# A change to a kernel

A Trainium2 kernel in Tile. Each change is traced through the code before it is run; then its result is given, and at the end why.

## The inputs

From the reference program:

~~~python
D_MODEL = 1024
BATCH = 1
SEQ = 256
DEPTH = 1
N_MIXERS = 2
EPS = 1e-6
ATT_Q_HEADS = 16
ATT_KV_HEADS = 4
ATT_GROUP = ATT_Q_HEADS // ATT_KV_HEADS
ATT_HEAD_DIM = 64
WINDOW = 128
ATT_BLOCK = 128
REL_BUCKETS = 32
REL_MAX_DIST = 128
RET_HEADS = 4
RET_QK_DIM = D_MODEL // RET_HEADS
RET_V_DIM = 2 * RET_QK_DIM
RET_CHUNK = 128
ROPE_BASE = 10000.0
FFN_HIDDEN = -(-8 * D_MODEL // (3 * 256)) * 256
DEPTH_2 = 2
GRID_W = 64
CTX_LEN = 256
LN_EPS = 1e-5
HEAD_DIM = 64
N_HEADS_A = D_MODEL // (2 * HEAD_DIM)
V_DIM = 2 * HEAD_DIM
QK_W = N_HEADS_A * 2 * HEAD_DIM
V_W = N_HEADS_A * V_DIM
ATTN_OUT = V_W
ATTN_SCALE = HEAD_DIM ** -0.5
Q_BLOCK = 128
ROPE_AXIS_PAIRS = HEAD_DIM // 4
CHUNK = 128
SGU_GROUPS = 4
SGU_W = D_MODEL // 2
SGU_GC = SGU_W // SGU_GROUPS
AB_IN = 2 * QK_W + V_W + 2 * SGU_W
AB_OUT = ATTN_OUT + SGU_W
AB_SPLITS = [QK_W, 2 * QK_W, 2 * QK_W + V_W, 2 * QK_W + V_W + SGU_W]
POOL_WINDOWS = (2, 4, 8, 16)
N_POOL_GROUPS = len(POOL_WINDOWS)
P_HEADS = 8
def setup_inputs(seed=0):
    out = dict(first_inputs(seed))
    for name, value in second_inputs(seed + 1).items():
        if name != "x":
            out[name + "_2"] = value
    return out
def setup_inputs(seed=0):
    import zlib
    import numpy as np
    out = dict(_drawn_inputs(seed))
    spreads = {}
    factors = {'att_sink': 64.0,
     'mix_norm_pre': 3.535,
     'mix_norm_post': 2.702,
     'ffn_norm_post': 3.246,
     'ada_b_2': 2.995,
     'diff_lam_2': 5.476,
     'diff_norm_g_2': 23.652,
     'sgu_ln_g_2': 22.225,
     'sgu_ln_b_2': 45.488,
     'sgu_b_2': 7.431,
     'pool_scale_2': 4.878}
    for name, (base, spread) in spreads.items():
        noise = np.random.default_rng([zlib.crc32(name.encode()), seed]).standard_normal(out[name].shape)
        drawn = base * np.exp(spread * noise) if base else spread * noise
        out[name] = __import__('jax').numpy.asarray(drawn.astype(out[name].dtype))
    for name, factor in factors.items():
        out[name] = (out[name] * factor).astype(out[name].dtype)
    return out
~~~

## The kernel

This version passes the check below. Parts that the changes do not touch are left out, as marked.

~~~python
# ... lines 1 to 3 stand in the diff
import concourse.bass as bass
import concourse.tile as tile
from concourse import mybir
from concourse._compat import with_exitstack
F32 = mybir.dt.float32
F32R = mybir.dt.float32r
F16 = mybir.dt.float16
I32 = mybir.dt.int32
U32 = mybir.dt.uint32
AF = mybir.ActivationFunctionType
OP = mybir.AluOpType
AX = mybir.AxisListType.X
P = 128
D = 1024
KD = 8
NTOK = 256
FFT = 22
EPS = 1e-6
LN_EPS = 1e-5
ALPHA = 4.0 ** 0.25
LAM_INIT = 0.8 - 0.6 * math.exp(-0.3 * 0)
NEG = -3.0e38
GSC = 16384.0
PAIRS = [(a, 16 // (a + 1)) for a in range(16)]
NCAND = sum(n for _, n in PAIRS)
C_MPRE, C_MPOST, C_FPRE, C_FPOST = 0, 8, 16, 24
C_AB1, C_CC, C_AB2 = 32, 80, 88
C_LNG, C_LNB = 184, 216
C_DNG, C_SGUB, C_PSC = 248, 249, 253
NCOLS = 261
K_ID, K_REV, K_COS, K_SIN, K_CAND = 0, 128, 256, 384, 512
NK = 512 + 64
LOOK = 2
class _Weights:
    def __init__(self, plan, load, split):
        self.plan, self.load, self.split = plan, load, split
        self.raw, self.parts = {}, {}
        self.loaded = self.done = self.used = 0
    def load_to(self, n):
        while self.loaded < min(n, len(self.plan)):
            self.raw[self.loaded] = self.load(self.plan[self.loaded][1])
            self.loaded += 1
    def split_to(self, n):
        while self.done < min(n, len(self.plan)):
            self.load_to(self.done + 1)
            r = self.raw.pop(self.done)
            self.parts[self.done] = self.split(r, self.plan[self.done][2])
            self.done += 1
            self.load_to(self.done + LOOK)
    def ahead(self, n):
        self.split_to(self.used + n)
    def use(self, key, look=LOOK):
        assert self.plan[self.used][0] == key, (self.plan[self.used][0], key)
        self.split_to(self.used + 1 + look)
        w = self.parts.pop(self.used)
        self.used += 1
        return w
def _plan(t):
    p = [(("q", j), t["att_q"][j], None) for j in range(8)]
    p += [(("o", k), t["att_o"][k], "big" if k >= 8 - O_TAIL else None) for k in range(8)]
    for j in range(FFT):
# ... lines 65 to 71 stand in the diff
            p += [(("pi", k), t["pool_in"][k], "pool" if k == 0 else None) for k in range(8)]
            p += [(("pg", k), t["pool_grp"][k], "big") for k in range(2)]
            p += [(("po", k), t["pool_out"][k], BIG[k % 2] if k >= 8 - TAIL else None) for k in range(8)]
        p += [(("wn", li, k), t["wn"][li, k], "pool" if k == 0 else None) for k in range(8)]
        p += [(("wq", li, g), t["wq"][li, g - 8], "pool" if g in Q_POOL else None) for g in range(8, 16)]
        def u(a, b):
            return [(("u", li, e), t["u"][li, e], None) for e in range(a, b)]
        def v(a, b):
            return [(("v", li, e), t["v"][li, e], BIG[e % 2] if e >= P - TAIL else None) for e in range(a, b)]
        p += u(0, 112) + v(0, 16) + u(112, 128) + v(16, 128)
    return p
TAIL = 4
# ... lines 84 to 94 stand in the diff
@with_exitstack
def tile_two_blocks(ctx: ExitStack, tc: tile.TileContext, t: dict, taps=None):
    nc = tc.nc
    ctx.enter_context(nc.allow_non_contiguous_dma(reason="bias table and small rows"))
    taps = taps or {}
    const = ctx.enter_context(tc.tile_pool(name="const", bufs=1))
    p_t4 = ctx.enter_context(tc.tile_pool(name="t4", bufs=4))
    p_raw = ctx.enter_context(tc.tile_pool(name="raw", bufs=5))
    p_hi = ctx.enter_context(tc.tile_pool(name="hi", bufs=3))
    p_lo = ctx.enter_context(tc.tile_pool(name="lo", bufs=3))
    p_h = ctx.enter_context(tc.tile_pool(name="hT", bufs=1))
    p_big = ctx.enter_context(tc.tile_pool(name="big", bufs=7))
    p_s1 = ctx.enter_context(tc.tile_pool(name="s1", bufs=5))
    p_sm = ctx.enter_context(tc.tile_pool(name="sm", bufs=16))
    p_c8 = ctx.enter_context(tc.tile_pool(name="c8", bufs=6))
    p_pk = ctx.enter_context(tc.tile_pool(name="pk", bufs=1))
    ps_mm = ctx.enter_context(tc.tile_pool(name="mm", bufs=8, space=bass.MemoryType.PSUM))
    p_dr = ctx.enter_context(tc.tile_pool(name="dr", bufs=1, space=bass.MemoryType.DRAM))
    ctx.enter_context(tc.manual_schedule())
    adma = nc.scalar.dma_start
    vec, act, pool, pe, dma = nc.vector, nc.scalar, nc.gpsimd, nc.tensor, nc.sync.dma_start
    def tap(name, src, view=None):
        if name in taps:
            dma(out=taps[name] if view is None else view(taps[name]), in_=src)
    def tap_acc(name, acc):
        if name in taps:
            for i in range(4):
                y = s1(512)
                vec.tensor_copy(out=y, in_=acc[i])
                tap(name, y, lambda a, i=i: a[i // 2 * P:i // 2 * P + P, i % 2 * 512:i % 2 * 512 + 512])
    def mm(shape):
        n = int(np.prod(shape[1:]))
        v = ps_mm.tile([P, 512], F32, tag="mm", name="mm")[:, 0:n]
        return v.rearrange("p (a b) -> p a b", b=shape[2]) if len(shape) == 3 else v
    def t4(n=1024, dt=F32):
        b = p_t4.tile([P, 1024], F32, tag="t4", name="t4")
        return (b if dt == F32 else b.bitcast(dt))[:, 0:n]
    def s1(n=256, dt=F32):
        return p_s1.tile([P, 512], dt, tag="s1", name="s1")[:, 0:n]
    def sm(n):
        return p_sm.tile([P, 16], F32, tag="sm", name="sm")[:, 0:n]
    def c8():
        return p_c8.tile([P, 8], F32, tag="c8", name="c8")
    def big(dt=F32):
        return p_big.tile([P, 4096], dt, tag="big", name="big")
    def big_T(dt, n=16):
        b = big(dt).rearrange("p (k n) -> p k n", n=NTOK)
        return [b[:, i * n:(i + 1) * n, :] for i in range(16 // n)]
    def hT_tiles():
        return (p_h.tile([P, KD, NTOK], F32R, tag="hTh", name="hTh"),
                p_h.tile([P, KD, NTOK], F32R, tag="hTl", name="hTl"))
    def chunks_of(x):
        return [x[:, i // 2, (i % 2) * 512:(i % 2) * 512 + 512] for i in range(4)]
    def load(src):
        r = p_raw.tile([P, 1024], F32, tag="raw", name="raw")
        dma(out=r, in_=src)
        return r
    def hilo(src, hi, lo, eng=None):
        act.activation(out=hi, in_=src, func=AF.Copy)
        (eng or vec).tensor_tensor(out=lo, in0=src, in1=hi.bitcast(F32), op=OP.subtract)
    spare = []
    def split(r, eng):
        if eng and "big" in eng:
            if not spare:
                b = big(F32R).rearrange("p (z c) -> p z c", z=4)
                spare.extend([(b[:, 0], b[:, 1]), (b[:, 2], b[:, 3])])
            hi, lo = spare.pop(0)
        else:
            hi = p_hi.tile([P, 1024], F32R, tag="hi", name="hi")
            lo = p_lo.tile([P, 1024], F32R, tag="lo", name="lo")
        hilo(r, hi, lo, pool if eng and "pool" in eng else vec)
        return hi, lo
    W = _Weights(_plan(t), load, split)
    def mm3(out, parts):
        n = len(parts)
        for i, (sh, sl, mh, ml) in enumerate(parts):
            pe.matmul(out, lhsT=sh, rhs=mh, start=(i == 0), stop=False)
            pe.matmul(out, lhsT=sh, rhs=ml, start=False, stop=False)
            pe.matmul(out, lhsT=sl, rhs=mh, start=False, stop=(i == n - 1))
    def gemm_t(out, w, hT):
        wh, wl = [x.rearrange("p (k c) -> p k c", c=P) for x in w]
        mm3(out, [(wh[:, k, :], wl[:, k, :], hT[0][:, k, :], hT[1][:, k, :]) for k in range(KD)])
    def gemm_n(acc, sT, w, first, last, halves=(0, 1)):
        (sh, sl), (wh, wl) = sT, w
        cs = [slice(c * 512, c * 512 + 512) for c in range(2)]
        for hf in halves:
            o = acc[hf * 2:hf * 2 + 2]
            tk = slice(hf * P, hf * P + P)
            for c in range(2):
                pe.matmul(o[c], lhsT=sh[:, tk], rhs=wh[:, cs[c]], start=first, stop=False)
            for c in range(2):
                pe.matmul(o[c], lhsT=sh[:, tk], rhs=wl[:, cs[c]], start=False, stop=False)
            for c in range(2):
                pe.matmul(o[c], lhsT=sl[:, tk], rhs=wh[:, cs[c]], start=False, stop=last)
    def ramp(left, tail):
        if tail < TAIL:
            return LOOK if left > tail else left
        return min(left + NEXT - 1, LOOK + max(0, tail + 4 - left))
    def gemm_rows(acc, sTs, keys, first=True, pumps=0, tail=2):
        n = len(sTs)
        for k in range(n - tail):
            gemm_n(acc, sTs[k], W.use(keys[k], ramp(n - k, tail)), first and k == 0, False)
            pump(pumps)
        return [(sTs[k], W.use(keys[k], ramp(n - k, tail))) for k in range(n - tail, n)]
# ... lines 199 to 219 left out
    def pump(n):
        while n > 0 and pending:
            try:
                next(pending[0])
# ... lines 224 to 229 left out
    def ada(w, row, mod, bcol, chunks, group=8, loaded=None, also=None):
        chunks = list(chunks)
        nxt = None if loaded else load(w[chunks[0]])
        for i, j in enumerate(chunks):
# ... lines 234 to 239 left out
            todo = [(r, row, mod)]
            if also:
                todo.insert(0, (also[2], *also[:2]))
            for o, c, m in todo:
# ... lines 244 to 247 left out
            if j % group == group - 1:
                s = slice(j - group + 1, j + 1)
                for o, c, m in todo:
                    vec.tensor_tensor(out=m[:, s], in0=m[:, s], in1=cols[:, bcol + s.start:bcol + s.stop], op=OP.add)
            yield
    def ada_pe(groups, pieces=None, defer=False):
        todo = [(g, q) for g in groups for q in range(4)]
        got = list(pieces or ())
        last = None
        for i, (g, q) in enumerate(todo):
            while not pieces and len(got) < min(i + 3, len(todo)):
                got.append(load(t["ada1n"][todo[len(got)]]))
# ... lines 260 to 351 left out
    def T_part(bs, fs, q, hf, sc, sh, dst, e1, e2, e3):
        f, tk = fs[q].rearrange("p (a b) -> p a b", b=NTOK), slice(hf * P, hf * P + P)
        for i in range(2):
# ... lines 355 to 357 left out
            elif e1:
# ... lines 359 to 384 left out
    def rms_rows(acc, row, hf):
        r = rms_scale(acc[hf * 2:hf * 2 + 2])
        y = [s1(512) for _ in range(2)]
# ... lines 388 to 435 left out
    def ln_last(acc, tail, grow, X, n, lgrow, lbrow, store):
        st_ = [new_stats() for _ in range(2)]
# ... lines 438 to 464 left out
    def ln_residual(acc, tail, grow, X, n, out, mid=None):
        st_ = [new_stats() for _ in range(2)]
# ... lines 467 to 495 left out
    def affine(X, n, lgrow, lbrow, engines):
        for i, (xc, nn) in enumerate(zip(chunks_of(X), chunks_of(n))):
# ... lines 498 to 528 left out
    W.load_to(W.used + 2)
# ... lines 530 to 553 left out
    acc = [mm([P, 512]) for _ in range(2)]
# ... lines 555 to 571 left out
    def ada_steps(n):
        for _ in range(n):
            next(first)
# ... lines 575 to 601 left out
    W.ahead(1)
    kv_mm(2)
    kv_mm(3)
    W.ahead(2)
    dma(out=kst[:, 256:], in_=t["kst"][:, 256:])
    dma(out=cols[:, C_AB2:], in_=t["cols"][:, C_AB2:])
    biases = [big()[:, 0:8 * 384].rearrange("p (h k) -> p h k", k=384) for _ in range(2)]
    bt = btab[:, :]
    for i in range(2):
        if i:
            W.load_to(W.used + 2)
        dma(out=biases[i], in_=bass.AP(tensor=bt.tensor, offset=bt.offset + 8 * i * 512,
                                       ap=[[1, P], [512, 8], [1, 384]]))
    def q_tile(j):
        b = mm([P, NTOK])
        gemm_t(b, W.use(("q", j), 1), hT)
# ... lines 618 to 635 left out
    def a_scores(j):
        kt, g = j // 4, j % 4
        b = [mm([P, 2, NTOK]) for _ in range(2)]
# ... lines 639 to 690 left out
    def o_tile(k):
        if k == 0:
            acc_o.extend(mm([P, 512]) for _ in range(4))
        gemm_n(acc_o, (oTh[:, k, :], oTl[:, k, :]), W.use(("o", k), 2), k == 0, False)
    for j in range(10):
# ... lines 696 to 704 left out
        W.ahead(1)
# ... lines 706 to 728 left out
    acc = acc_o
# ... lines 730 to 733 left out
    next(more)
# ... lines 735 to 740 left out
    for _ in range(2):
        next(more)
# ... lines 743 to 745 left out
    next(more)
    T_half(bs, N, 0)
    for _ in range(3):
        next(more)
# ... lines 750 to 759 left out
    for _ in more:
        pass
    T_last(bs, fs, out)
    W.ahead(2)
# ... lines 764 to 785 left out
    for j in range(FFT):
        b = mm([P, 2, NTOK])
        gemm_t(b[:, 0, :], W.use(("fi", j, 0)), hT)
# ... lines 789 to 794 left out
        gemm_t(b[:, 1, :], W.use(("fi", j, 1)), hT)
        prev = (j, b)
    ff_post(*prev)
    acc = [mm([P, 512]) for _ in range(4)]
    for k in range(FFT - 4):
# ... lines 800 to 803 left out
        gemm_n(acc, uT[k], W.use(("fo", k)), k == 0, False)
# ... lines 805 to 842 left out
    todo = []
    def do_next():
        if todo:
            todo.pop(0)()
    def ab_evac(gidx, o4):
        q4 = gidx % 2 * 4
        q5 = gidx % 2 * 512
        if gidx < 4:
            dst, off = (qT, 0) if gidx < 2 else (kT, 256)
# ... lines 852 to 859 left out
            todo.extend(steps[i] for i in ((0, 2, 1, 3) if gidx == 1 else range(4)))
            if gidx >= 2:
                todo.append(lambda: [ctx_copy(hf) for hf in range(2)])
                todo.append(lambda: [nat_T(rs[2 + hf], dst[:, q4:q4 + 4, hf * P:hf * P + P]) for hf in range(2)])
        elif gidx < 6:
            todo.insert(0, lambda: [act.activation(out=vA[:, (i + 2) % 4, q5:q5 + 512], in_=o4[i], func=AF.Copy)
                                 for i in range(4)])
        else:
            todo.append(lambda: [act.activation(out=(gu if gidx == 6 else gv)[:, hf, :], in_=o4[hf],
                                                func=AF.Gelu_apprx_tanh) for hf in range(2)])
    def ab_group(gidx, pumps=0, lead=0):
        kvg = 2 <= gidx < 6
        if not kvg:
            do_next()
# ... lines 874 to 884 left out
                    pe.matmul(o, lhsT=s[1][:, k, tk], rhs=wh[:, c], start=False, stop=(k == 7))
        ws = []
        for k2 in range(lead):
            ws.append(W.use(("ab", gidx, k2), 1))
            tile_mm(k2, ws[k2], csrc)
            yield
        o4.update({i: mm([P, 512]) for i in range(2)})
        srcs = [(hT, i, o4[i]) for i in range(2)]
        for k2 in range(4):
            if k2 < lead:
                tile_mm(k2, ws[k2], srcs)
            else:
                tile_mm(k2, W.use(("ab", gidx, k2)), csrc + srcs)
            for _ in range(len(o4) // 2):
                do_next()
            pump(int((k2 + 1) * pumps) - int(k2 * pumps))
            if k2 == 3:
                ab_evac(gidx, o4)
            yield
    def lam_prep():
        lamv = t4(256)
        dma(out=lamv, in_=t["diff_lam"].partition_broadcast(P))
        for i in range(2):
            vec.scalar_tensor_tensor(out=s1(64), in0=lamv[:, i * 128:i * 128 + 64], scalar=1.0,
                                     in1=lamv[:, i * 128 + 64:i * 128 + 128], op0=OP.mult, op1=OP.mult,
                                     accum_out=lam[:, i:i + 1])
        act.activation(out=lam[:, 0:2], in_=lam[:, 0:2], func=AF.Exp)
        vec.tensor_tensor(out=lam[:, 2:3], in0=lam[:, 0:1], in1=lam[:, 1:2], op=OP.subtract)
        vec.tensor_scalar(out=lam[:, 3:4], in0=lam[:, 2:3], scalar1=LAM_INIT, scalar2=-1.0, op0=OP.add, op1=OP.mult)
    iota2 = const.tile([P, P, 2], F16, name="iota2")
    cand16 = const.tile([P, 2, 8, 16], F16, name="cand16")
    rank16 = const.tile([P, 16, 16], F16, name="rank16")
    dng = const.tile([P, 1], F32, name="dng")
    vec.tensor_scalar(out=dng, in0=cols[:, C_DNG:C_DNG + 1], scalar1=1.0 - LAM_INIT, scalar2=None, op0=OP.mult)
    c1 = big_T(F32R)[0]
    cat = {}
    for i in range(4):
        cat[i] = (c1[:, i, :], c1[:, 8 + i, :])
        cat[8 + i] = (c1[:, 4 + i, :], c1[:, 12 + i, :])
    def gate_steps():
        sws = s1(512).rearrange("p (g c) -> p g c", c=P)
        dma(out=sws, in_=t["sgu_w"])
        ln = ccrow
        dma(out=ln, in_=t["sgu_ln"].partition_broadcast(P))
        yield
        for hf in range(2):
            mu, rs = ln_stats(gv[:, hf, :])
            vec.tensor_scalar(out=gv[:, hf, :], in0=gv[:, hf, :], scalar1=mu, scalar2=rs, op0=OP.subtract, op1=OP.mult)
            vec.tensor_tensor(out=gv[:, hf, :], in0=gv[:, hf, :], in1=ln[:, 0:512], op=OP.mult)
            vec.tensor_tensor(out=gv[:, hf, :], in0=gv[:, hf, :], in1=ln[:, 512:1024], op=OP.add)
            yield
        for hf in range(2):
            b = mm([P, 4, P])
            for g in range(4):
                pe.matmul(b[:, g, :], lhsT=sws[:, g, :], rhs=gv[:, hf, g * P:g * P + P], start=True, stop=True)
            for g in range(4):
                vec.scalar_tensor_tensor(out=gu[:, hf, g * P:g * P + P], in0=b[:, g, :],
                                         scalar=cols[:, C_SGUB + g:C_SGUB + g + 1],
                                         in1=gu[:, hf, g * P:g * P + P], op0=OP.add, op1=OP.mult)
            yield
        for g2 in range(2):
            b = mm([P, 2, NTOK])
            for i in range(2):
                g = g2 * 2 + i
                for hf in range(2):
                    pe.transpose(b[:, i, hf * P:hf * P + P], gu[:, hf, g * P:g * P + P], ident)
            s = slice(4 + g2 * 2, 6 + g2 * 2)
            hilo(b, c1[:, s, :], c1[:, 8 + s.start:8 + s.stop, :])
            yield
    hT = hT_tiles()
    groups = [ab_group(gidx, pumps, 2 * (gidx == AB_ORDER[0])) for gidx, pumps in zip(AB_ORDER, AB_PUMPS)]
    gemm_tail(acc, tail, 0)
    gemm_tail(acc, tail, 1)
    yr = rms_rows(acc, prow, 0)
    rms_residual(yr, X, 0)
    next(groups[0])
    bs = T_banks()
    T_half(bs, X, 0)
    yr = rms_rows(acc, prow, 1)
    rms_residual(yr, X, 1)
# ... lines 965 to 976 stand in the diff
            dma(out=iota_f, in_=t["iota"])
    vec.tensor_copy(out=cand16.rearrange("p z j k -> p (z j) k"), in_=cand_c[:, 0:16].unsqueeze(2).to_broadcast([P, 16, 16]))
    vec.tensor_copy(out=rank16, in_=cand_c[:, 16:32].unsqueeze(2).to_broadcast([P, 16, 16]))
    vec.tensor_copy(out=iota2, in_=iota_f.rearrange("p (i n) -> p i n", n=4)[:, :, 0:2])
    while len(todo) > KEEP:
        do_next()
    drain()
    def d_scores(u):
        h, hf = divmod(u, 2)
        e2 = t4()
        e = [e2[:, 0:512], e2[:, 512:1024]]
        ms, bk = [], []
        for m in range(2):
            b = mm([P, 512])
            pr = slice(64 * m, 64 * m + 64)
            pe.matmul(b, lhsT=qT[pr, h, hf * P:hf * P + P], rhs=kT[pr, h, :], start=True, stop=True)
            bk.append(b)
        mx = sm(2)
        for m in range(2):
            vec.tensor_reduce(out=mx[:, m:m + 1], in_=bk[m], axis=AX, op=OP.max)
        vec.tensor_scalar(out=mx, in0=mx, scalar1=-0.125, scalar2=None, op0=OP.mult)
        st["s", u] = e, bk, mx
    def d_exp(u):
        e, bk, mx = st.pop(("s", u))
        dn = sm(2)
        for m in range(2):
            act.activation(out=e[m], in_=bk[m], func=AF.Exp, bias=mx[:, m:m + 1], scale=0.125,
                           accum_out=dn[:, m:m + 1])
        st["e", u] = e, dn
    def d_scale(u):
        e, dn = st.pop(("e", u))
        rc = sm(2)
        vec.reciprocal(out=rc, in_=dn)
        vec.tensor_tensor(out=rc[:, 1:2], in0=rc[:, 1:2], in1=lam[:, 3:4], op=OP.mult)
        act.activation(out=e[1], in_=e[1], func=AF.Copy, scale=rc[:, 1:2])
        st["m", u] = e, rc
    def d_mix(u):
        e, rc = st.pop(("m", u))
        vec.scalar_tensor_tensor(out=e[0], in0=e[0], scalar=rc[:, 0:1], in1=e[1], op0=OP.mult, op1=OP.add)
        st["p", u] = e[0]
    def d_transpose(u):
        p = st.pop(("p", u))
        b = mm([P, 4, P])
        for s in range(4):
            pe.transpose(b[:, s, :], p[:, s * P:s * P + P], ident)
        aT = rp[u % 4].rearrange("p (s q) -> p s q", q=P)
        act.activation(out=aT, in_=b, func=AF.Copy)
        st["t", u] = aT
    def d_values(u):
        h, hf = divmod(u, 2)
        aT = st.pop(("t", u))
        if hf == 0:
            st["o", h] = mm([P, 4, P])
        ob = st["o", h]
        for s in range(4):
            pe.matmul(ob[:, hf, :], lhsT=aT[:, s, :], rhs=vA[:, s, h * P:h * P + P], start=(s == 0), stop=(s == 3))
    def d_squares(h):
        ob = st["o", h]
        ss = sm(2)
        for z in range(2):
            act.activation(out=s1(P), in_=ob[:, z, :], func=AF.Square, accum_out=ss[:, z:z + 1])
        st["q", h] = ss
    def d_rms(h):
        r = sm(2)
        rsqrt(r, st.pop(("q", h)), LN_EPS, 1.0 / P)
        st["r", h] = r
    def d_on(h):
        ob, r = st["o", h], st.pop(("r", h))
        on = s1()
        for z in range(2):
            vec.tensor_scalar(out=on[:, z * P:z * P + P], in0=ob[:, z, :], scalar1=r[:, z:z + 1], scalar2=None,
                              op0=OP.mult)
        st["n", h] = on
    def d_flip(h):
        on = st.pop(("n", h))
        b = st["o", h].rearrange("p a b -> p (a b)")[:, 256:512]
        for z in range(2):
            pe.transpose(b[:, z * P:z * P + P], on[:, z * P:z * P + P], ident)
    def d_out(h):
        b = st.pop(("o", h)).rearrange("p a b -> p (a b)")[:, 256:512]
        f = s1()
        act.activation(out=f, in_=b, func=AF.Copy, scale=dng)
        hilo(f, cat[h][0], cat[h][1])
    def at(u, first, step=2, n=8):
        h, odd = divmod(u - first, step)
        return h if not odd and 0 <= h < n else None
    acc = None
    c2 = big_T(F32R)[0]
# ... lines 1065 to 1080 stand in the diff
            d_scale(u - 1)
        if u < 16:
            d_scores(u)
        if at(u, 7) is not None:
            d_out(at(u, 7))
        if at(u, 6) is not None:
            d_on(at(u, 6))
        if 0 <= u - 1 < 16:
            d_mix(u - 1)
        if 0 <= u - 2 < 16:
            d_transpose(u - 2)
        if 0 <= u - 3 < 16:
            d_values(u - 3)
        if u < 16:
            d_exp(u)
        if at(u, 5) is not None:
            d_rms(at(u, 5))
        for _ in range((2, 2, 1, 1, 1, 1)[u - 16] if u >= 16 else 0):
# ... lines 1099 to 1105 stand in the diff
    tail = gemm_rows(acc, [cat[k] for k in ab_out], [("abo", k) for k in ab_out], False, tail=TAIL)
    def peer(li, hT, zacc, mod, before_a, ada_next, after):
        A = {}
        qhb, scr = big(), big()
        qh = qhb.rearrange("p (g n) -> p g n", n=NTOK)
        sc_ = scr.rearrange("p (s g k) -> p s g k", g=16, k=P)
        keys = []
        for i in range(2):
            kt_ = t4()
            dma(out=kt_, in_=t["keys"][li][:, i * 1024:i * 1024 + 1024])
            keys.append(kt_.rearrange("p (g k) -> p g k", k=P))
        top_t = t4()
        tv = top_t[:, 0:512].rearrange("p (r k) -> p r k", k=16)
        ti = top_t[:, 512:1024].bitcast(U32).rearrange("p (r k) -> p r k", k=16)
        tops = {}
        pk16 = p_pk.tile([P, 2, NTOK // 2, 2, 2], F16, tag="pk16", name="pk16")
        def grp(g):
            return A[g].rearrange("p (i n) -> p i n", n=NTOK)
        def q_group(g):
            b = mm([P, NTOK])
            gemm_t(b, W.use(("wq", li, g)), hT)
            return b
        nat = big()[:, 0:2048].rearrange("p (s d) -> p s d", s=2)
        def q_flip(g):
            b = mm([P, NTOK])
            for hf in range(2):
                pe.transpose(b[:, hf * P:hf * P + P], nat[:, hf, g * P:g * P + P], ident)
            return b
        def q_evac(g, b):
            act.activation(out=qh[:, g, :], in_=b, func=AF.Copy)
        def s_group(g):
            b = mm([P, 2, P])
            for hf in range(2):
                pe.matmul(b[:, hf, :], lhsT=qh[:, g, hf * P:hf * P + P], rhs=keys[g // 8][:, g % 8, :],
                          start=True, stop=True)
            act.activation(out=sc_[:, :, g, :], in_=b, func=AF.Copy)
            fill_q.append((2.1, lambda: top16([(sc_[:, hf, g, :], tv[:, hf * 16 + g, :], ti[:, hf * 16 + g, :])
                                               for hf in range(2)])))
        def top16(rows):
            for o in (0, 8):
                for s, v, i in rows:
                    vec.max(out=v[:, o:o + 8], in_=s)
                for s, v, i in rows:
                    vec.max_index(out=i[:, o:o + 8], in_max=v[:, o:o + 8], in_values=s)
                if o == 0:
                    for s, v, i in rows:
                        vec.match_replace(out=s, in_to_replace=v[:, 0:8], in_values=s, imm_value=NEG)
        cs = qhb[:, 512:512 + 16 * NCAND].rearrange("p (h c) -> p h c", c=NCAND)
        dup = qhb[:, 0:512].bitcast(F16).rearrange("p (z h c d) -> p z h c d", z=2, c=16, d=2)
        pos, over = [qhb[:, o:o + 128].bitcast(F16) for o in (1536, 1664)]
        rk = qhb[:, 1792:2048].bitcast(F16).rearrange("p (z n) -> p z n", z=2)
        scr16 = scr.bitcast(F16)
        i12 = qhb[:, 3072:3584]
        gt = qhb[:, 3584:3840].rearrange("p (h k) -> p h k", k=16)
        def cands():
            tv4 = tv.rearrange("p (h z) k -> p h z k", z=2)
            tops["b"] = t4()
            off = 0
            for a in range(9):
                n = PAIRS[a][1] if a < 8 else 8
                x, y = ((tv4[:, :, 1, 0:n], tv4[:, :, 0, a:a + 1]) if a < 8 else (tv4[:, :, 0, 8:16], tv4[:, :, 1, 0:1]))
                vec.tensor_tensor(out=cs[:, :, off:off + n], in0=x, in1=y.to_broadcast([P, 16, n]), op=OP.add)
                off += n
        def bs_bp():
            b = tops["b"]
            return (b[:, 0:256].rearrange("p (h k) -> p h k", k=16),
                    b[:, 256:512].bitcast(U32).rearrange("p (h k) -> p h k", k=16))
        def best(h):
            bs, bp = bs_bp()
            top16([(cs[:, i, :], bs[:, i, :], bp[:, i, :]) for i in (h, h + 1)])
        def ranks(part):
            ends = scr16[:, 0:4096].rearrange("p (z j h k) -> p z j h k", z=2, j=8, k=16)
            if part == 0:
                vec.tensor_copy(out=dup.rearrange("p z h c d -> p h z c d"), in_=ti.rearrange("p (h z) c -> p h z c", z=2).unsqueeze(4).to_broadcast([P, 16, 2, 16, 2]))
            elif part == 1:
                vec.tensor_copy(out=pos, in_=bs_bp()[1].rearrange("p h k -> p (h k)"))
                vec.tensor_tensor(out=ends[:, 0], in0=pos.rearrange("p (h k) -> p h k", k=16).unsqueeze(1).to_broadcast([P, 8, 16, 16]),
                                  in1=cand16[:, 0].unsqueeze(2).to_broadcast([P, 8, 16, 16]), op=OP.is_ge)
            elif part == 2:
                vec.tensor_tensor(out=ends[:, 1], in0=ends[:, 0], in1=cand16[:, 1].unsqueeze(2).to_broadcast([P, 8, 16, 16]),
# ... lines 1186 to 1299 left out
        def a_tile(e):
            w = W.use(("u", li, e))
# ... lines 1302 to 1314 left out
        def w_pair(e2, room=None):
            w = grp(e2 // 8)[:, (e2 % 8) * 2:(e2 % 8) * 2 + 2, :]
            if room is None:
                wh, wl = [s1(512, F32R).rearrange("p (a n) -> p a n", n=NTOK) for _ in range(2)]
# ... lines 1319 to 1322 left out
        def v_tile(e, nxt=True):
            if ("w", e // 2) not in held:
                w_pair(e // 2)
            w = W.use(("v", li, e), ramp(P - e, TAIL))
# ... lines 1327 to 1332 left out
            if e < P - TAIL:
                gemm_n(acc, sT, w, e == 0, False)
                if e % 2 == 0 and held_next:
                    w_pair(held_next.pop())
                if e == P - TAIL - 1:
# ... lines 1338 to 1342 left out
        for k in range(2, 8):
            gemm_n(zacc, (hT[0][:, k, :], hT[1][:, k, :]), W.use(("wn", li, k)), False, k == 7)
        for i, (c, e) in enumerate(zip(chunks_of(nat), (act, vec, act, vec))):
# ... lines 1346 to 1376 left out
        acc = [mm([P, 512]) for _ in range(4)]
# ... lines 1378 to 1403 left out
    def early_rows(key, hT):
        zacc, held = [], []
        def rows(hf):
            if hf == 0:
                held.extend(W.use(key(k), 1 - k) for k in range(2))
                zacc.extend(mm([P, 512]) for _ in range(4))
            for k in range(2):
                gemm_n(zacc, (hT()[0][:, k, :], hT()[1][:, k, :]), held[k], k == 0, False, (hf,))
        return zacc, rows
    def layer_tail(li, acc, tail, grow, scsh, mod, xn, after, ada_next=None):
# ... lines 1414 to 1418 left out
        W.ahead(2)
# ... lines 1420 to 1422 left out
        acc, xn, grow, tail, out = peer(li, hT, zacc, mod, before_a, ada_next, after)
# ... lines 1424 to 1443 left out
    W.ahead(2)
# ... lines 1445 to 1451 left out
    acc = zacc
# ... lines 1453 to 1459 left out
    mb = [mm([P, 2, NTOK]) for _ in range(4)]
    act.activation(out=zc[2], in_=acc[2], func=AF.Copy)
    vec.tensor_copy(out=zc[3], in_=acc[3])
    W.ahead(5)
# ... lines 1464 to 1482 left out
    for q in range(2):
        wh, wl = [x.rearrange("p (g k e) -> p g k e", k=2, e=NTOK) for x in W.use(("pg", q), 1 - q)]
# ... lines 1485 to 1495 left out
    acc = [mm([P, 512]) for _ in range(4)]
    tail = gemm_rows(acc, [(gTh[:, k, :], gTl[:, k, :]) for k in range(8)], [("po", k) for k in range(8)], tail=TAIL)
# ... lines 1498 to 1506 left out
def _shape_constants():
# ... lines 1508 to 1518 left out
    first = np.cumsum([0] + [n for _, n in PAIRS[:8]])
# ... lines 1520 to 1536 left out
def _layout(i):
# ... lines 1538 to 1559 left out
    out["ab_in"] = i["ab_w_in_2"][0].reshape(4, 2, P, 8, 512).transpose(3, 0, 2, 1, 4).reshape(8, 4, P, 1024)
    out["ab_out"] = i["ab_w_out_2"][0].reshape(12, P, D)
# ... lines 1562 to 1575 left out
def kernel(**inputs):
    import concourse.bacc as bacc
    from concourse.bass_utils import run_bass_kernel_spmd
# ... lines 1579 to 1588 left out
~~~

## The check

Each version is built for the chip and then run in the instruction-level simulator with its race detector on. The run must end, and the outputs must be finite and agree with the reference within bounds. A version can fail by a data race, a semaphore race, a deadlock, NaN or inf, wrong values, a read of memory that it has not written, or a refusal by the build. The simulator fills memory that was never written with NaN and refuses most reads of bytes that still belong to an earlier tile. Tile gives a tile its slot at its first write; tiles of one tag take their slots in the order in which the code first writes them, while other ready work may be reordered; a deadlock over slots is found when the kernel is built.

## Change 1, to the kernel above

~~~diff
--- before.py
+++ after.py
@@ -1,3 +1,4 @@
+import itertools
 import math
 from contextlib import ExitStack
 import numpy as np
@@ -65,7 +66,7 @@
         p += [(("fi", j, z), t["ffn_in"][z * FFT + j], None) for z in range(2)]
     p += [(("fo", k), t["ffn_out"][k], None) for k in range(FFT)]
     for g in AB_ORDER:
-        p += [(("ab", g, k), t["ab_in"][g, k], "pool" if g == AB_ORDER[-1] else None) for k in range(4)]
+        p += [(("ab", g, k), t["ab_in"][g, k], None) for k in range(4)]
     p += [(("abo", k), t["ab_out"][k], BIG[AB_OUT_ORDER.index(k) % 2] if k in AB_OUT_ORDER[-TAIL:] else None) for k in AB_OUT_ORDER]
     for li in range(2):
         if li == 1:
@@ -84,11 +85,11 @@
 NEXT = 3
 O_TAIL = 2
 BIG = ("big", "big")
-AB_PUMPS = (1,) * 7 + (0,)
+AB_PUMPS = (1,) * 5 + (0,) * 3
 KEEP = 2
 ADA_AT = 36
-AB_ORDER = (2, 0, 6, 7, 3, 4, 5, 1)
-AB_OUT_ORDER = (8, 9, 10, 11, 0, 1, 2, 3, 4, 5, 6, 7)
+AB_ORDER = (2, 0, 3, 4, 5, 1, 6, 7)
+AB_OUT_ORDER = (0, 1, 2, 3, 4, 5, 8, 9, 10, 11, 6, 7)
 Q_POOL = (9, 12, 15)
 Q_ORDER = ((8,), (9, 0), (10, 1), (11, 2), (12, 3), (13, 4), (14, 5), (15, 6, 7), ())
 G_STEP = 1.4
@@ -965,12 +966,9 @@
     T_half(bs, X, 1)
     next(groups[0])
     T_out(bs, sc, sh, hT, "ab_hx")
-    for gidx, g in zip(AB_ORDER[:-1], groups):
+    for gidx, g in zip(AB_ORDER[:-3], groups):
         for _ in g:
             pass
-        if gidx == 7:
-            gate = gate_steps()
-            todo.extend([lambda: next(gate, None)] * 7)
         if gidx == 4:
             lam_prep()
             iota_f = t4(512)
@@ -1065,16 +1063,21 @@
     for i in range(4):
         cat[4 + i] = (c2[:, i, :], c2[:, 4 + i, :])
     ab_out = list(AB_OUT_ORDER)
+    beside = itertools.chain(*groups[-3:])
     for u in range(16 + 6):
         if u == 16:
             grow = row_pe(mod2[:, 16:24])
         if u == 7:
             while todo:
                 do_next()
-        if u < 4:
-            next(groups[-1])
-        elif u < 7:
-            do_next()
+        if u == 15:
+            gate = gate_steps()
+            todo.extend([lambda: next(gate, None)] * 7)
+        if u < 16 and u % 4 < 3:
+            next(beside)
+        else:
+            for _ in range(1 if u < 15 else 2):
+                do_next()
         if at(u, 5) is not None:
             d_squares(at(u, 5))
         if 0 <= u - 1 < 16:
@@ -1099,7 +1102,7 @@
             if acc is None:
                 acc = [mm([P, 512]) for _ in range(4)]
             k = ab_out.pop(0)
-            gemm_n(acc, cat[k], W.use(("abo", k), ramp(len(ab_out) + 1, TAIL)), k == 8, False)
+            gemm_n(acc, cat[k], W.use(("abo", k), ramp(len(ab_out) + 1, TAIL)), k == AB_OUT_ORDER[0], False)
         if at(u, 6) is not None:
             d_flip(at(u, 6))
     scsh = ln_fold(0, mod2)
~~~

### Trace

1. The diff, in order.
 - `import itertools`: a name only.
 - `_plan`: the last group's weights lose "pool", so their `lo` is written by `vec`. Tags raw, hi and lo are unchanged.
 - `AB_PUMPS`: five ones, then three zeros.
 - `AB_ORDER` becomes (2,0,3,4,5,1,6,7). `AB_OUT_ORDER` becomes (0,1,2,3,4,5,8,9,10,11,6,7).
 - Main loop: five groups instead of seven, with the gate hook removed.
 - Head loop: `beside` chains groups 1, 6 and 7. The gate is created at u == 15, and the `next`/`do_next` pacing is new. Touched: mm banks, `qT`, `gu`, `gv`, `ccrow`, s1, `c1`.
 - `gemm_n` first flag: `k == AB_OUT_ORDER[0]`.

2. Weight order. `W.use` asserts the plan key. The plan walks `AB_ORDER`, and so does `groups`. `zip(AB_ORDER[:-3], groups)` runs 2,0,3,4,5, and then `groups[-3:]` is 1,6,7. The abo plan and `ab_out` both follow `AB_OUT_ORDER`. No printed `W.use` for another key stands between group 7 and abo. The assert holds.

3. Count of `next(beside)`. Only the group equal to `AB_ORDER[0]` = 2 has a lead, so 1, 6 and 7 yield four times each, 12 in all. The condition `u < 16 and u % 4 < 3` holds at u = 0,1,2,4,5,6,8,9,10,12,13,14, which is 12 calls. Thus g1 takes u=0,1,2,4; g6 takes 5,6,8,9; g7 takes 10,12,13,14. The fifth call ends g1 and enters g6 through `chain`, so `StopIteration` never escapes. The last `ab_evac` stands before the fourth yield, so it runs at u=14.

4. Is `qT` for heads 4 to 7 written before its first read? `d_scores(8)` is the first reader with h=4. g1 evacuates at u=4 and queues steps 0,2,1,3. At u=5 g6's opening `do_next()` and the one in k2=0 run steps 0 and 2. At u=6 one more runs step 1. At u=7 `while todo` runs step 3. All are traced before u=8, and `kT` group 3's items were queued before groups 4 and 5, whose eight calls each clear them.

5. Do those steps collide with `rp[u % 4]`? What `rs` is stands in omitted lines. Suppose it is `rp[0]` and `rp[1]`. `d_values(0)` reads rp[0] at u=3 and `d_values(1)` reads rp[1] at u=4, while the steps write at u=5 and u=6. Steps 2 and 3 read at u=5 and at the top of u=7, ahead of `d_transpose(4)` (rp[0], in u=6) and `d_transpose(5)` (rp[1], later in u=7). Even the aliased case keeps its order.

6. Leftover before the loop. After group 5, todo is [vA copy], within KEEP=2. It still holds group 5's four banks. At u=0 g1 begins with `do_next()`, which drains them before g1's first matmul and long before `d_values(0)` at u=3.

7. Group 3 now follows group 0. Group 2 leaves six items and group 0 consumes five (1+4), leaving nat_T, then adds four steps. Group 3, a kv group, skips the opening `do_next`. Banks: group 0's two plus its own four make 6, and the two `nat_T` calls add at most 2, giving 8. Steps 0 to 3 follow within k2=0..2. Eight banks exist, so this fits, subject to the omitted body of `nat_T`.

8. PSUM in the head loop. Scores hold 2 banks until `d_exp`. `st["o", h]` is first written at u=2h+3 and last read by `d_out` at 2h+7, ahead of `d_values` there, so 2 are live. A transpose adds 1 and a group 2: the total is 7. At u=5 g6 writes first while g1 keeps one or two banks: with o[0] that is at most 5, and g1's are read off by u=6. No cycle appears.

9. From u=16 `acc` takes 4. At u=17's start: acc 4, o[5] and o[6], and one gate bank at a time, making 7. At u=18: acc 4, o[6] and o[7], and a gate bank, making 7. Each gate step reads its bank out before it yields. Score banks are gone, since `u < 16` guards them.

10. Gate timing against `cat`. At u=15 todo is [gelu gv] plus seven, and two calls run the gelu and the loads. u=16 runs both normalisations, u=17 both `sgu_w` matmul steps, u=18 both transpose steps. `cat[8..11]` are complete at u=18. `gu` got its gelu at u=10. The matmul reads only `sws` and `gv`, both written.

11. Output rows. The counts (2,2,1,1,1,1) consume 0,1 at u=16; 2,3 at 17; 4 at 18; 5 at 19; 8 at 20; 9 at 21. `d_out(4)` is at u=15 and `d_out(5)` at 17, so 4 and 5 are ready, and 8 and 9 are too. The tail is 10,11,6,7, used after the loop, and `d_out(7)` runs at u=21. No `cat` entry is read before it is written.

12. Accumulation flags. The first row popped is 0, and `k == AB_OUT_ORDER[0]` gives start on all four banks. With the old `k == 8` this order would start late, but the edit covers it. A start matmul clears bits over its own bank only, and each `acc` tile owns one.

13. Tail splits. `BIG` now marks 10,11,6,7, the last four as before. `ramp` sees the same `left` values 12 down to 5, so `spare` takes its two big tiles at the same places (left 7, u=19). hi and lo see the same depth.

14. Does something overwrite `ccrow` while the gate owns it? Its DMA is at u=15, its reads at u=16. `drain()` ends pending ada work earlier. `row_pe(mod2[:, 16:24])` stands between them at u=16, and its body is left out, so whether it writes `ccrow` is unseen.

15. Other lifetimes. `gu`/`gv` now live to u=18 instead of u≈6, beside `c2`, first written at u=15. Their allocation is omitted, so a big-slot total of seven cannot be formed. `hT` lives to u=14, and no second `hT_tiles()` call is printed before `layer_tail`. `sws` holds one of five s1 slots for u=15 to 17, beside short-lived temporaries: at most one `on` or `f`, and the squares output. t4 holds two `e2` tiles up to u=15, as in the older loop. With slots drawn from free ones, these pass.

16. Engine rules. Dropping "pool" moves an SBUF subtract from GpSimd to VectorE, which is legal. The gelu reads PSUM on ScalarE. No new operand kind appears.

17. Weighing. The counts that could break (12 nexts, seven gate steps, qT by u=8, `cat` readiness, the start flag, eight banks) all close on printed lines, subject to the omitted bodies of `nat_T` and the evacuation steps. The riskiest new access is the gate chain running late, beside `row_pe` and `acc`. Its outputs are closed by `range(1 if u < 15 else 2)`, which finishes at u=18 against a first read at u=20. Residual risk sits in `ccrow` and big slots in unseen lines. The forecast is a pass.

Verdict before the run: it passes the check (chance of passing: 80 in 100).

### Result

The version passed the check. It also gave the right result on a Trainium2 chip.

## Why change 1 passed

A near version read memory that it had not written, or went out of bounds:

~~~text
RuntimeError: Attempt to read data for psum tensor mm_5330 (id: 207) accessed memory that's potentially conflicting with
  - mm_5259 (line 128, id: 202)
~~~

From that version to this one:

~~~diff
--- before.py
+++ after.py
@@ -1103,5 +1103,5 @@
                 acc = [mm([P, 512]) for _ in range(4)]
             k = ab_out.pop(0)
-            gemm_n(acc, cat[k], W.use(("abo", k), ramp(len(ab_out) + 1, TAIL)), k == 8, False)
+            gemm_n(acc, cat[k], W.use(("abo", k), ramp(len(ab_out) + 1, TAIL)), k == AB_OUT_ORDER[0], False)
         if at(u, 6) is not None:
             d_flip(at(u, 6))
~~~

The place where it could most easily break is the first write to the output accumulators. The new `AB_OUT_ORDER` begins with 0, so row 0 is now the first `gemm_n` into `acc = [mm([P, 512]) for _ in range(4)]`. The flag `k == AB_OUT_ORDER[0]` makes that row's `sh`×`wh` matmul carry `start=True` in each of the four banks, so it overwrites what earlier `mm` tiles left there.

The near version kept `k == 8`. Rows 0 to 5 then went into the fresh tiles with `start=False`. Its message says that a read of `mm_5330` met bytes of `mm_5259`. Likely `mm_5330` is one of the `acc` tiles and the read is the matmul's accumulate; the message does not name the instruction. The flag is the only line that differs. The Trainium skill's PSUM page gives the rule: a matmul without `first_mm` adds where the written bit is set. By that page, row 8's late start would also have discarded rows 0 to 5 at u=20. On a chip this would be wrong sums (not run).

The rest of the order is kept by the pacing. `next(beside)` runs 12 times for three groups of four yields. The seven gate steps end at u=18, before row 8 at u=20. `d_out(4)` and `d_out(5)` run at u=15 and u=17, before rows 4 and 5 at u=18 and u=19.

The trace in hindsight. The forecast was right. Step 12 decided it: it foresaw that `k == 8` "would start late". Steps 3, 10 and 11 recount correctly.

Step 13 is false in "two big tiles at the same places (left 7, u=19)": by `ramp`, the first is taken at left 7 (u=19) and the second at left 6 (u=20). Step 15 is false in "instead of u≈6": in the old order the gelu of `gv` and the seven gate steps are eight items, and group 3's eight `do_next` calls clear them before the head loop.

Steps 5, 7, 8, 14 and 15 rested partly on left-out lines: `rs`, `nat_T`, the bodies of the evacuation steps, `row_pe`, and where `gu` and `gv` are allocated. The pass settles for this check that no fault arose there, and the chip run gave the right result too.

To carry over. When the order of rows summed into a PSUM tile changes, check that the start flag follows the row now issued first into each bank, and that every row's operand is written before its new turn.
